# A change to a kernel

A Trainium2 kernel in Tile for eight cores. Each change is traced through the code before it is run; then its result is given, and at the end why.

## The inputs

From the reference program:

~~~python
D_MODEL = 1024
BATCH = 1
SEQ = 512
DEPTH = 2
GRID_W = 64
CTX_LEN = 256
HEAD_DIM = 64
NA_HEADS = 6
NA_WIN_R = 8
NA_WIN_C = 16
SG_GROUPS = 4
SG_CHUNK = 128
GQA_Q_HEADS = 6
GQA_KV_HEADS = 2
Q_BLOCK = 128
ROPE_THETA = 10000.0
D_A = NA_HEADS * HEAD_DIM
D_B = SG_GROUPS * HEAD_DIM
D_C = GQA_Q_HEADS * HEAD_DIM
D_MIX = D_A + D_B + D_C
D_KV_C = GQA_KV_HEADS * HEAD_DIM
IN_SIZES = (D_A, D_A, D_A, 2 * D_B, D_C, D_KV_C, D_KV_C)
D_IN = 3 * D_A + 2 * D_B + D_C + 2 * D_KV_C
D_FF = int(math.ceil(8 * D_MODEL / 3 / 256)) * 256
N_MOD = 6
ALPHA = (2 * DEPTH) ** 0.25
BETA = (8 * DEPTH) ** -0.25
LN_EPS = 1e-6
kernel_name = "hybrid_na_sgmlp_gqa_deepnorm_prefix"
_drawn_inputs = setup_float32
def setup_float32(seed: int = 0) -> dict:
    key = jax.random.key(0)
    ks = jax.random.split(key, 24)
    n = jax.random.normal
    f = jnp.float32
    return {
        "x": n(ks[0], (BATCH, SEQ, D_MODEL), f),
        "c": n(ks[1], (BATCH, D_MODEL), f),
        "ctx": n(ks[2], (BATCH, CTX_LEN, D_MODEL), f),
        "c_ctx": n(ks[3], (D_MODEL,), f),
        "w_mod": n(ks[4], (DEPTH, D_MODEL, N_MOD * D_MODEL), f) * (0.5 * D_MODEL ** -0.5),
        "b_mod": n(ks[5], (DEPTH, N_MOD * D_MODEL), f) * 0.02,
        "w_in": n(ks[6], (DEPTH, D_MODEL, D_IN), f) * D_MODEL ** -0.5,
        "rpb": n(ks[7], (DEPTH, NA_HEADS, 2 * NA_WIN_R - 1, 2 * NA_WIN_C - 1), f) * 0.02,
        "w_s": n(ks[8], (DEPTH, SG_GROUPS, SG_CHUNK, SG_CHUNK), f) * SG_CHUNK ** -0.5,
        "b_s": n(ks[9], (DEPTH, SG_GROUPS, SG_CHUNK), f) * 0.02,
        "g_sgu": 1.0 + 0.02 * n(ks[10], (DEPTH, D_B), f),
        "g_q": 1.0 + 0.02 * n(ks[11], (DEPTH, HEAD_DIM), f),
        "g_k": 1.0 + 0.02 * n(ks[12], (DEPTH, HEAD_DIM), f),
        "g_out": 1.0 + 0.02 * n(ks[13], (DEPTH, D_MIX), f),
        "w_o": n(ks[14], (DEPTH, D_MIX, D_MODEL), f) * (D_MIX ** -0.5 * BETA),
        "ln1_g": 1.0 + 0.02 * n(ks[15], (DEPTH, D_MODEL), f),
        "ln1_b": 0.02 * n(ks[16], (DEPTH, D_MODEL), f),
        "w_ffn_in": n(ks[17], (DEPTH, D_MODEL, 2 * D_FF), f) * D_MODEL ** -0.5,
        "w_ffn_out": n(ks[18], (DEPTH, D_FF, D_MODEL), f) * (D_FF ** -0.5 * BETA),
        "ln2_g": 1.0 + 0.02 * n(ks[19], (DEPTH, D_MODEL), f),
        "ln2_b": 0.02 * n(ks[20], (DEPTH, D_MODEL), f),
    }
def setup_float32(seed=0):
    import zlib
    import numpy as np
    out = dict(_drawn_inputs(seed))
    spreads = {}
    factors = {'b_mod': 3.26, 'rpb': 8.0, 'b_s': 8.0, 'g_sgu': 8.0, 'g_q': 8.0, 'g_k': 8.0, 'g_out': 8.0}
    for name, (base, spread) in spreads.items():
        noise = np.random.default_rng([zlib.crc32(name.encode()), seed]).standard_normal(out[name].shape)
        drawn = base * np.exp(spread * noise) if base else spread * noise
        out[name] = jnp.asarray(drawn.astype(out[name].dtype))
    for name, factor in factors.items():
        out[name] = (out[name] * factor).astype(out[name].dtype)
    return out
def setup_inputs():
    return {k: jnp.asarray(v).astype(jnp.bfloat16) for k, v in setup_float32(0).items()}
~~~

## The kernel

This version passes the check below. Parts that the changes do not touch are left out, as marked.

~~~python
import contextlib
import numpy as np
import concourse.bass as bass
from concourse import mybir
BF = mybir.dt.bfloat16
H = mybir.dt.float16
F32 = mybir.dt.float32
ALU = mybir.AluOpType
ACT = mybir.ActivationFunctionType
AX = mybir.AxisListType
G8 = [list(range(8))]
EPS = 1e-6
# ... lines 13 to 25 left out
def const_tables():
# ... lines 27 to 41 left out
    C = np.zeros((8, 96, 2, 2, 16), np.float32)
    S = np.zeros((8, 96, 2, 2, 16), np.float32)
    C[:, 64:] = 1.0
    C[:, :64, :, 0] = C[:, :64, :, 1] = cos.reshape(8, 64, 2, 16)
    S[:, :64, :, 0] = -sin.reshape(8, 64, 2, 16)
    S[:, :64, :, 1] = sin.reshape(8, 64, 2, 16)
    CS = np.stack([C.reshape(8, 96, 64), S.reshape(8, 96, 64)], 2)
    return J, mask, np.ascontiguousarray(CS)
def kernel(tc, ins, outs):
# ... lines 51 to 62 left out
    with (
        tc.sbuf_pool(name="cst", bufs=1) as cst,
        tc.sbuf_pool(name="wts", bufs=1) as wts,
        tc.sbuf_pool(name="act", bufs=1) as act,
        tc.sbuf_pool(name="wk", bufs=1) as wk,
        tc.psum_pool(name="psS", bufs=2) as psS,
        tc.psum_pool(name="psB", bufs=4) as psB,
        contextlib.ExitStack() as stack,
        contextlib.ExitStack() as stack2,
    ):
        def bank2(name):
            return psS.tile([128, 2, 512], F32, tag="S", name=name)
        def bank1(name, dt=F32):
            return psB.tile([128, 512 if dt == F32 else 1024], dt, tag="B", name=name)
        stack.enter_context(tc.manual_schedule(engines={mybir.EngineType.PE, mybir.EngineType.SP}))
        def gather(parts, stream=None):
            trig = []
            with tc.collective(replica_groups=G8, shared_outs=[p[0] for p in parts], sems=len(parts),
                               stream=stream) as cc:
                incs = []
                for (dst, src, pat), sem in zip(parts, cc.sems):
                    if pat is None:
                        incs.append(cc.remote_dma_broadcast_einops(dst, src, remote_sem=sem,
                                                                   rearrange="R P S F -> S P R F"))
                    else:
                        incs.append(cc.remote_dma_broadcast_einops(dst, src, remote_sem=sem, repeat=pat))
                    trig.append(cc.last_trigger)
                for (dst, src, pat), sem, inc in zip(parts, cc.sems, incs):
                    cc.wait_inc(sem, inc, acquire=[dst])
            return trig
        def after(dma, trig):
            tc.add_manual_dep(dma.ins, trig.ins.name, SYNC, reason="weights stream behind the exchange")
# ... lines 95 to 98 left out
        xtok = act.tile([96, 1024], BF, name="xtok", tag="big", bufs=5)
# ... lines 100 to 104 left out
        def load_wm(l, j):
            t = wts.tile([128, 8, 256], BF, name=f"wm{l}{j}", tag="wm", bufs=2)
# ... lines 107 to 112 left out
        def load_brow(l):
            ds = []
            for j in range(3):
                lj = l * 3 + j
                dst = brow[0][:] if lj == 0 else brow[1][2 * lj - 2:2 * lj, :]
                if lj:
                    ds.append(D.dma_start(out=dst, in_=ins["b_mod"][l, bass.ds(pid * 256 + j * 2048, 256)].rearrange(
# ... lines 120 to 160 left out
        def warm(bank, n):
            for _ in range(2 * n):
                mm(bank[:, 0:256], lhsT=ident[:], rhs=wz[:], start=True, stop=True)
        th = wk.tile([16, 2, 128], F32, tag="fa", bufs=2, name="th")
# ... lines 165 to 173 left out
        pt = bank1("pt", H)
# ... lines 175 to 178 left out
        def bias_cols(i):
            n = (2, 10)[i]
            pb = bank1(f"pb{i}", BF)
# ... lines 182 to 200 left out
        def mod_blocks(name, blocks, defer=False):
            nb = len(blocks)
            ps = bank1(f"pm{name}")
# ... lines 204 to 210 left out
            for bi, (l, j) in enumerate(blocks):
                c0 = l * 6 + j * 2
                ready = V.tensor_tensor(snd[:, bi * 2:bi * 2 + 2, :], pv[:, bi * 2:bi * 2 + 2, :],
                                bcol[:, c0:c0 + 2].unsqueeze(2).to_broadcast([128, 2, 2]), op=ALU.add)
            rcv = cst.tile([128, 8, nb * 4], F32, name=f"mr{name}")
            tr = gather([(rcv[:], snd[:].rearrange("p a v -> p (a v)"), "R p f -> S p R f")])
# ... lines 217 to 231 left out
        def load_small(l):
            ds = []
            ds.append(D.dma_start(out=wsr[0:64, l], in_=ins["w_s"][l, :, bass.ds(p2, 64), :].rearrange("g p q -> p g q")))
            ds.append(D.dma_start(out=wsr[64:96, l],
                                  in_=ins["w_s"][l, :, bass.ds(p4, 32), :].rearrange("g p q -> p g q")))
            with nc.allow_non_contiguous_dma(reason="small bias load"):
                ds.append(D.dma_start(out=bsr[0:64, l], in_=ins["b_s"][l, :, bass.ds(p2, 64)].rearrange("g p -> p g")))
                ds.append(D.dma_start(out=bsr[64:96, l], in_=ins["b_s"][l, :, bass.ds(p4, 32)].rearrange("g p -> p g")))
# ... lines 240 to 243 left out
        def ln_gen(u, n, name, box, bank=None, tg="", fine=False):
            sq = wk.tile([128, 8, n], BF, tag=f"sq{n}{tg}", name=f"sq{name}")
            V.tensor_tensor(sq[:], u, u, op=ALU.mult)
            yield
            st = bank(f"st{name}")[:, 0] if bank else bank1(f"st{name}")
# ... lines 249 to 251 left out
            for k in range(8):
                mm(sv[:, 1, :], lhsT=ones[:], rhs=sq[:, k], start=(k == 0), stop=(k == 7))
# ... lines 254 to 265 left out
            if fine:
                yield
            V.tensor_tensor(d[:], d[:], rs[:].unsqueeze(1).to_broadcast([128, 8, n]), op=ALU.mult)
            box.append(d[:])
        def postsum_gen(xin, ypsum, gE, n, name, box, bank=None, tg="", fine=False):
# ... lines 271 to 275 left out
            yield from ln_gen(u[:], n, name, box, bank, tg, fine)
# ... lines 277 to 285 left out
        def expand_mod(l, sc, sh, v):
            expand((f"m{sc}", l, v), mraw(l, sc, v))
            expand((f"m{sh}", l, v), mraw(l, sh, v))
# ... lines 289 to 291 left out
        def twonorm_gen(xdst, xin, ypsum, gE, n, ig, l, scE, shE, hdsts, name, bank=None, tg="", fine=False):
            box = []
            yield from postsum_gen(xin, ypsum, gE, n, name, box, bank, tg, fine)
            affine(xdst, box[0], (f"ln{ig // 2}g", l, 0), (f"ln{ig // 2}b", l, 0))
            if hdsts is not None:
                yield from ln_gen(xdst, n, f"h{name}", box, bank, tg, fine)
                affine(hdsts, box[1], scE, shE)
        def step(g):
            return next(g, StopIteration) is not StopIteration
        def fast(g):
            with tc.high_priority():
                return step(g)
        def lazy(g):
            while step(g):
                pass
        def drain(*gs):
            for g in gs:
                while fast(g):
                    pass
        biasb, wsx, wsc = [], [], []
        def bias_setup(l):
            pr_ = bank1(f"prr{l}", BF)
            tp(pr_[0:62, 0:24], rr[:, l, :], ident[0:24, 0:24])
            rT = cst.tile([62, 24], BF, name=f"rT{l}")
            V.tensor_copy(rT[:], pr_[0:62, 0:24])
            yield
            bb = cst.tile([128, 3, 8, 64], BF, name=f"bias{l}", tag="bias")
            biasb.append(bb)
            pbks = []
            for q in range(2):
                pbk = bank2(f"pbk{l}{q}")
                for ci in range(32):
                    cp = q * 32 + ci
                    mm(pbk[:, ci // 16, (ci % 16) * 24:(ci % 16) * 24 + 24],
                       lhsT=Jt[:, 63 - cp:127 - cp, :].rearrange("p x h -> p (x h)"), rhs=rT[:], start=True, stop=True)
                pbks.append(pbk)
                yield
            for q, pbk in enumerate(pbks):
                for b in range(2):
                    c0 = q * 32 + b * 16
                    V.tensor_tensor(
                        bb[:].rearrange("p a i c -> p (a i) c")[:, :, c0:c0 + 16],
                        pbk[:, b, 0:384].rearrange("p (c a) -> p a c", a=24),
                        maskt[:, c0:c0 + 16].unsqueeze(1).to_broadcast([128, 24, 16]), op=ALU.add)
                    yield
        h = act.tile([128, 8, 96], H, tag="h", bufs=2, name="h0")
        A.activation(bag[:, 2:3], bag[:, 1:2], ACT.Ln, bias=epsc[0:96])
        A.activation(bag[:, 3:4], bag[:, 2:3], ACT.Exp, scale=-0.5)
        xh0 = act.tile([96, 1024], H, tag="big", bufs=5, name="xh0")
        V.tensor_scalar(xh0[:], xtok[:], bag[:, 0:1], bag[:, 3:4], op0=ALU.subtract, op1=ALU.mult)
        pxh = bank1("pxh", H)
        warm(bank1("pwm"), 1)
        for k in range(8):
            tp(pxh[:, k * 96:(k + 1) * 96], xh0[:, k * 128:(k + 1) * 128], identh[0:96, 0:96])
        px = bank1("px", BF)
        for k in range(8):
            tp(px[:, k * 96:(k + 1) * 96], xtok[:, k * 128:(k + 1) * 128], ident[0:96, 0:96])
        xT = act.tile([128, 8, 96], H, tag="xT", bufs=2, name="xT0")
        xhT = wk.tile([128, 8, 96], H, tag="rB", bufs=2, name="xhT0")
        V.tensor_copy(xhT[:].rearrange("p k t -> p (k t)"), pxh[:, 0:768])
        cols_a()
        m0 = modg[0, 0]
        ks = 6
        for k in range(ks, 8):
            for v, (a, b) in enumerate(((0, 64), (64, 96))):
                A.activation(h[:, k, a:b], xhT[:, k, a:b], ACT.Identity, bias=m0[:, 0, v, k:k + 1], scale=m0[:, 1, v, k:k + 1])
        for half, op in ((1, ALU.mult), (0, ALU.add)):
            for v, (a, b) in enumerate(((0, 64), (64, 96))):
                V.tensor_tensor(h[:, 0:ks, a:b], (xhT if half else h)[:, 0:ks, a:b],
                                m0[:, half, v, 0:ks].unsqueeze(2).to_broadcast([128, ks, b - a]), op=op)
        A.copy(xT[:].rearrange("p k t -> p (k t)"), px[:, 0:768])
        ropeC, ropeS = [], []
        def rope_tables(l, e):
            rc = cst.tile([96, 8, 64], F32, name=f"rc{l}")
            rsn = cst.tile([96, 8, 64], F32, name=f"rsn{l}")
            ropeC.append(rc)
            ropeS.append(rsn)
            for i, (a, b) in ((1, (6, 8)), (0, (0, 6))):
                g8 = cst.tile([96, 2, 64], F32, name=f"g8{l}{i}", tag="g8", bufs=2)
                e.tensor_scalar(g8[:, 0, :], gqk[:, i, l, :], 1.0 if i else 0.125, None, op0=ALU.mult)
                gv4 = g8[:].rearrange("p w (a s f) -> p w a s f", a=2, s=2)
                for s in range(2):
                    e.tensor_copy(gv4[:, 1, :, s, :], gv4[:, 0, :, 1 - s, :])
                for t, w in ((rc, 0), (rsn, 1)):
                    e.tensor_tensor(t[:, a:b, :], CSt[:, w, :].unsqueeze(1).to_broadcast([96, b - a, 64]),
                                    g8[:, w, :].unsqueeze(1).to_broadcast([96, b - a, 64]), op=ALU.mult)
                yield
        tabs0 = rope_tables(0, V)
        step(tabs0)
        bdx = act.tile([128, 6, 128], H, name="bdx")
        bdc = act.tile([128, 3, 2, 64], H, name="bdc")
        P.memset(bdx[:], 0.0)
        P.memset(bdc[:], 0.0)
# ... lines 385 to 391 stand in the diff
                    next(g)
                except StopIteration as e:
                    return e.value
        def project_kv(*a):
            return drain_ret(kv_gen(*a))
        def kv_gen(l, p0, p1, name, gate=None, nw=0):
            w = win[l]
            n = p1 - p0
            pr_ = slice(p0, p1)
            if l not in gk:
                gk[l] = act.tile([128, 8, 4, 96], H, name=f"gk{l}", tag="gk")
                gvt[l] = act.tile([96, 8, 776], H, name=f"gv{l}", tag="gv")
            hh = h[:, :, p0:p1]
            tpos = dict(tile_position=(0, 64)) if p0 else {}
            pkv = bank1(f"pkv{name}")
            warm(pkv, nw)
            for k in range(8):
                mm(pkv[pr_, 0:256], lhsT=hh[:, k, :], rhs=w[:, k, 2048:2304], start=(k == 0), stop=(k == 7), **tpos)
            if p0 == 0:
                sh[l] = (wk.tile([96, 8, 64], H, tag="qr", name=f"qr{name}"),
                         wk.tile([96, 776], H, tag="vs", name=f"vs{name}"))
            qr, vs = sh[l]
            sfx = "c" if p0 else ""
            def rope_gen(src, h0, h1, dsts):
                nh = h1 - h0
                qk = wk.tile([96, 384 if p0 == 0 else 128], F32, tag="rB" + sfx, bufs=2, name=f"qk{name}{h0}")
                A.copy(qk[pr_, 0:nh * 64], src)
                sq = wk.tile([96, 384 if p0 == 0 else 128], F32, tag="rB" + sfx, bufs=2, name=f"qsq{name}{h0}")
                A.activation(sq[pr_, 0:nh * 64], src, ACT.Square)
                ss = wk.tile([96, 8], F32, tag="qss" + sfx, name=f"qss{name}{h0}")
                V.tensor_reduce(ss[pr_, 0:nh], sq[pr_, 0:nh * 64].rearrange("p (h c) -> p h c", c=64), axis=AX.X,
                                op=ALU.add)
                yield
                A.activation(ss[pr_, 0:nh], ss[pr_, 0:nh], ACT.Ln, scale=1.0 / 64, bias=epsc[pr_])
                A.activation(ss[pr_, 0:nh], ss[pr_, 0:nh], ACT.Exp, scale=-0.5)
                t1 = wk.tile([96, 384 if p0 == 0 else 128], F32, tag="rA" + sfx, bufs=2, name=f"t1{name}{h0}")
                t2 = wk.tile([96, 384 if p0 == 0 else 128], F32, tag="rA" + sfx, bufs=2, name=f"t2{name}{h0}")
                V.tensor_tensor(t1[pr_, 0:nh * 64], qk[pr_, 0:nh * 64],
                                ropeC[l][pr_, h0:h1, :].rearrange("p h c -> p (h c)"), op=ALU.mult)
                for s in range(2):
                    q5 = qk[pr_, 0:nh * 64].rearrange("p (h a s f) -> p (h a) s f", a=2, s=2, f=16)
                    t5 = t2[pr_, 0:nh * 64].rearrange("p (h a s f) -> p (h a) s f", a=2, s=2, f=16)
                    r5 = ropeS[l][pr_, h0:h1, :].rearrange("p h (a s f) -> p (h a) s f", a=2, s=2)
                    V.tensor_tensor(t5[:, :, s, :], q5[:, :, 1 - s, :], r5[:, :, s, :], op=ALU.mult)
                yield
                V.tensor_tensor(t1[pr_, 0:nh * 64], t1[pr_, 0:nh * 64], t2[pr_, 0:nh * 64], op=ALU.add)
                for a, b, dst in dsts:
                    V.tensor_tensor(dst, t1[pr_, a * 64:b * 64].rearrange("p (h c) -> p h c", c=64),
                                    ss[pr_, a:b].unsqueeze(2).to_broadcast([n, b - a, 64]), op=ALU.mult)
            rg = rope_gen(pkv[pr_, 0:128], 6, 8, [(0, 2, qr[pr_, 6:8, :])])
            step(rg)
            kT = wk.tile([128, 4, 96], H, tag=f"kT{p0}", name=f"kT{name}")
            pkz = bank1(f"pk{name}")
            for pr in range(3):
# ... lines 446 to 453 stand in the diff
            pvv = bank1(f"pvv{name}")
            for k in range(8):
# ... lines 456 to 461 stand in the diff
            if n == 96:
# ... lines 463 to 469 stand in the diff
        def project_q(l, p0, p1, name, qr, rope):
            project_qa(l, p0, p1, name)
            drain(project_qc(l, p0, p1, name, qr, rope))
        def project_qa(l, p0, p1, name):
            w = win[l]
            n = p1 - p0
            pr_ = slice(p0, p1)
            hh = h[:, :, p0:p1]
            if True:
                pqa = bank1(f"pqa{name}")
                for pr in range(3):
                    for k in range(8):
                        mm(pqa[:, pr * n:(pr + 1) * n], lhsT=w[:, k, pr * 128:(pr + 1) * 128],
                           rhs=hh[:, k, :], start=(k == 0), stop=(k == 7))
                qa3 = pqa[:, 0:3 * n].rearrange("p (a t) -> p a t", a=3)
                for hf in range(2):
                    r = slice(hf * 64, hf * 64 + 64)
                    A.activation(bdx[r, 0:3, hf:128:2], qa3[r, :, 0:64], ACT.Copy, scale=0.125)
                    if n == 96:
                        A.activation(bdc[r, :, 0, hf * 32:hf * 32 + 32], qa3[r, :, 64:96], ACT.Copy, scale=0.125)
        def project_qc(l, p0, p1, name, qr, rope):
            w = win[l]
            pr_ = slice(p0, p1)
            hh = h[:, :, p0:p1]
            if True:
                pqc = bank1(f"pqc{name}")
                for k in range(8):
                    mm(pqc[pr_, 0:384], lhsT=hh[:, k, :], rhs=w[:, k, 1664:2048], start=(k == 0), stop=(k == 7))
                yield from rope(pqc[pr_, 0:384], 0, 6, [(b * 3, b * 3 + 3, qr[pr_, 0:6, :].rearrange("p (a b) c -> p b a c", b=2)[:, b])
                                             for b in range(2)])
        def flip_q(l, p0, p1, name, qr):
            n = p1 - p0
            pr_ = slice(p0, p1)
            if True:
                pqt = bank1(f"pqt{name}", H)
                for i in range(3):
                    tp(pqt[:, i * n:(i + 1) * n], qr[pr_, 2 * i:2 * i + 2, :].rearrange("p a c -> p (a c)"),
                       identh[pr_, pr_])
                q3 = pqt[:, 0:3 * n].rearrange("p (a t) -> p a t", a=3)
                for hf in range(2):
                    r = slice(hf * 64, hf * 64 + 64)
                    V.tensor_copy(bdx[r, 3:6, hf:128:2], q3[r, :, 0:64])
                    if n == 96:
                        V.tensor_copy(bdc[r, :, 1, hf * 32:hf * 32 + 32], q3[r, :, 64:96])
        def project_z(l, p0, p1, name, vs, gate=None):
            w = win[l]
            n = p1 - p0
            pr_ = slice(p0, p1)
            hh = h[:, :, p0:p1]
            if True:
                z = wk.tile([96, 512], F32, tag="z", name=f"z{name}")
                z2 = wk.tile([96, 512], F32, tag="z2", name=f"z2{name}")
                z2s[l] = z2
                for a, b in ((256, 512), (0, 256)):
                    pz = bank1(f"pz{name}{a}")
                    for k in range(8):
                        mm(pz[pr_, a:b], lhsT=hh[:, k, :], rhs=w[:, k, 1152 + a:1152 + b], start=(k == 0), stop=(k == 7))
                    zz, z2z = z[pr_, a:b], z2[pr_, a:b]
                    A.copy(zz, pz[pr_, a:b])
                    A.activation(z2z, pz[pr_, a:b], ACT.Square)
                    yield
                    V.tensor_scalar(z2z, z2z, 0.044715, 1.0, op0=ALU.mult, op1=ALU.add)
                    V.tensor_tensor(z2z, z2z, zz, op=ALU.mult)
                    V.tensor_scalar(z2z, z2z, -25.0, None, op0=ALU.max)
                    yield
                    sigmoid(z2z, z2z, z2z, scale=1.5957691216057308)
                    yield
                    V.tensor_tensor(z2z, z2z, zz, op=ALU.mult)
                    if a:
                        bs_ = wk.tile([96, 6], F32, tag="bst", name=f"bst{name}")
                        V.bn_stats(bs_[pr_], z2z)
                        bg = wk.tile([96, 4], F32, tag="bag", name=f"bag{name}")
                        V.bn_aggr(bg[pr_, 0:2], bs_[pr_])
                        yield
                        A.activation(bg[pr_, 2:3], bg[pr_, 1:2], ACT.Ln, bias=epsc[pr_])
                        A.activation(bg[pr_, 3:4], bg[pr_, 2:3], ACT.Exp, scale=-0.5)
                        yield
                        vn = wk.tile([96, 256], H, tag="vn", name=f"vn{name}")
                        V.tensor_scalar(vn[pr_], z2z, bg[pr_, 0:1], bg[pr_, 3:4], op0=ALU.subtract, op1=ALU.mult)
                        V.tensor_tensor(vs[pr_, 520:776], vn[pr_], gsg[pr_, l, :], op=ALU.mult)
                        tr_s = gather([(gvt[l][pr_, :, 520:776], vs[pr_, 520:776], "R p f -> S p R f")], stream="sg")
                        if gate:
                            gate(tr_s)
                        yield
# ... lines 554 to 558 left out
        def load_ffn(l):
# ... lines 560 to 563 left out
            ds.append(D.dma_start(out=wfo[l][:, 0:2, :],
                                  in_=ins["w_ffn_out"][l, 0:256, :].rearrange("(k p) n -> p k n", p=128)))
            ds.append(D.dma_start(out=wfo[l][0:96, 2, :], in_=ins["w_ffn_out"][l, 256:352, :]))
            return ds
        def gate0(trig):
            ds = load_win(0, [(1664, 2048), (1408, 1664)])
            ds.append(D.dma_start(out=gsg[:], in_=ins["g_sgu"][:, :].unsqueeze(0).broadcast_to([96, NL, 256])))
            ds += load_win(0, [(1152, 1408)])
            ds += load_brow(0) + load_brow(1) + [load_wm(0, 1), load_wm(0, 2)] + load_vrow() + load_small(0)
            for d_ in ds:
                after(d_, trig[0])
        def gate_s(trig):
            global_tr.append(trig)
        global_tr = []
        vcol = cst.tile([128, 5, NL, 8], F32, name="vcol")
        def cols():
            pvv_ = bank1("pvv_", BF)
            tp(pvv_[:, 0:80], vrow[:], ident[0:80, 0:80])
            V.tensor_copy(vcol[:].rearrange("p a l k -> p (a l k)"), pvv_[:, 0:80])
        def spat_setup(l):
            wx = cst.tile([64, 2, 4, 64], BF, name=f"wsx{l}", tag="wsx")
            pwx = bank1(f"pwx{l}")
# ... lines 586 to 591 left out
            wsx.append(wx)
            if l == 0:
                wc = cst.tile([96, 4, 4, 32], BF, name=f"wsc{l}")
                pwc = bank1(f"pwc{l}")
# ... lines 596 to 601 left out
                wsc.append(wc)
        B0 = bias_setup(0)
        pj0 = project_kv(0, 0, 96, "j0", gate0, 4)
        drain(B0)
        project_qa(0, 0, 96, "j0")
        step(tabs0)
        z0 = project_z(0, 0, 96, "j0", pj0[2], gate_s)
        q0 = project_qc(0, 0, 96, "j0", pj0[0], pj0[1])
        def pv_(ob, PT, q0, qs, hd, u, l, tpos):
            vc0 = hd * 65 if u < 3 else 390 + (hd - 6) // 3 * 65
            for r in range(8):
                mm(ob, lhsT=PT[:, r, q0:q0 + qs[0]:qs[1]] if qs[1] > 1 else PT[:, r, q0:q0 + qs[0]],
                   rhs=gvt[l][:, r, vc0:vc0 + 65], start=(r == 0), stop=(r == 7), **tpos)
        def heads_of(u):
            return [(hf, 2 * u + hf if u < 3 else 6 + hf * 3 + (u - 3)) for hf in range(2)]
        def finish_gen(on, O, rows, c0, name):
            n = rows.stop - rows.start
            rden = wk.tile([96, 6], F32, tag="rden", bufs=2, name=f"rden{name}")
            Ov = O[rows, 0:390].rearrange("p (h c) -> p h c", c=65)
            V.reciprocal(rden[rows], Ov[:, :, 64])
            V.tensor_tensor(on[rows, c0:c0 + 384].rearrange("p (h c) -> p h c", c=64), Ov[:, :, 0:64],
                            rden[rows].unsqueeze(2).to_broadcast([n, 6, 64]), op=ALU.mult)
            yield
            yield from group_norm_gen(on, rows, c0, 384, name)
# ... lines 626 to 631 left out
        def group_norm_gen(on, rows, c0, width, name):
            junk = wk.tile([96, 384], BF, tag="junk", name=f"junk{name}")
            ssq = wk.tile([96, 2], F32, tag="ssq", bufs=2, name=f"ssq{name}")
            A.activation(junk[rows, 0:width], on[rows, c0:c0 + width], ACT.Square, accum_out=ssq[rows, 0:1])
            A.activation(ssq[rows, 1:2], ssq[rows, 0:1], ACT.Ln, scale=1.0 / width, bias=epsc[rows])
            A.activation(ssq[rows, 1:2], ssq[rows, 1:2], ACT.Exp, scale=-0.5)
            yield
            V.tensor_scalar(on[rows, c0:c0 + width], on[rows, c0:c0 + width], ssq[rows, 1:2], None, op0=ALU.mult)
        def attention_x(l, on, plan, nwarm=4):
# ... lines 641 to 643 left out
            def scores(u):
                ks = u if u < 3 else 3
                S = bank2(f"S{l}{u}")
                if u == 0:
                    warm(S[:, 0], nwarm)
                for b in range(2):
                    sp = S[:, b, 0:384]
                    mm(sp, lhsT=bdx[:, u, :], rhs=gk[l][:, b * 4:b * 4 + 4, ks, :], start=True, stop=(u >= 3))
# ... lines 652 to 654 left out
                Ss[u] = S
            def rowmax(u):
                mx = wk.tile([128, 1], F32, tag="mx", bufs=4, name=f"mx{l}{u}")
                V.tensor_reduce(mx[:], Ss[u][:, :, 0:384], axis=AX.XY, op=ALU.max, negate=True)
                mxs[u] = mx
            def expo(u):
                Pms[u] = wk.tile([128, 8, 96], H, tag="Pm", bufs=2, name=f"Pm{l}{u}")
                S, mx = Ss[u], mxs[u]
                A.activation(Pms[u][:].rearrange("p (b r) c -> p b (r c)", b=2), S[:, :, 0:384], ACT.Exp, bias=mx[:])
            def flip(u):
                pT = bank1(f"pT{l}{u}", H)
# ... lines 666 to 668 left out
            def unload(u, on_dve):
                PTs[u] = wk.tile([96, 8, 128], H, tag="PT", bufs=2, name=f"PT{l}{u}")
                (V.tensor_copy if on_dve else A.copy)(PTs[u][:].rearrange("p r q -> p (r q)"), pTs[u][0:96, :])
            def values(u):
                if u % 3 == 0:
                    Os[u // 3] = bank1(f"O{l}{u}")
# ... lines 675 to 679 left out
            for op in plan:
                if not isinstance(op, str):
                    op()
                elif op[0] == "C":
                    unload(int(op[1]), op[2] == "d")
                elif op[0] == "W":
                    nwb[0] += 1
                    warm(bank1(f"wb{l}{nwb[0]}"), int(op[1]))
                elif op[0] == "N":
                    step(fin[int(op[1])])
                else:
                    dict(S=scores, M=rowmax, E=expo, F=flip, V=values)[op[0]](int(op[1]))
        def attention_c(l, on):
# ... lines 693 to 695 left out
            def scores(gi):
                S = bank2(f"Sc{l}{gi}")[:, 0]
                for ui in range(2):
                    u = gi * 2 + ui
                    mm(S[ui * 64:ui * 64 + 64, 0:256], lhsT=bdc[:, u % 3, u // 3, :],
                       rhs=gk[l][:, :, u if u < 3 else 3, 64:96], start=True, stop=True, tile_position=(0, ui * 64))
                mx = wk.tile([128, 1], F32, tag="mx", bufs=4, name=f"mxc{l}{gi}")
                V.tensor_reduce(mx[:], S[:, 0:256], axis=AX.X, op=ALU.max, negate=True)
                A.activation(pc[gi][:, :, 64:96], S[:, 0:256].rearrange("p (r c) -> p r c", c=32), ACT.Exp, bias=mx[:])
            def flip(gi):
                pT = psS.tile([128, 2, 1024], H, tag="S", name=f"pTc{l}{gi}")[:, 0]
                for r in range(8):
                    tp(pT[0:96, r * 128:(r + 1) * 128], pc[gi][:, r, :], identh[:])
                PTs[gi] = wk.tile([96, 8, 128], H, tag="rB", bufs=2, name=f"PTc{l}{gi}")
# ... lines 710 to 717 left out
            yield
            flip(0)
            yield
            scores(1)
            values(0)
            yield
            flip(1)
            yield
            scores(2)
            values(1)
            yield
            flip(2)
            finish_heads(on, O2[:, 0], rows, 0, f"c{l}0")
            yield
# ... lines 732 to 734 left out
        def spat_in(l, rows):
            if rows.start == 0:
                vx = wk.tile([64, 2, 256], H, tag="vx", name=f"vx{l}")
                V.tensor_copy(vx[:], gvt[l][0:64, bass.ds((pidv // 2) * 2, 2), 520:776])
            else:
                vx = wk.tile([96, 4, 256], H, tag="vx", name=f"vcx{l}")
                V.tensor_copy(vx[64:96], gvt[l][64:96, bass.ds((pidv // 4) * 4, 4), 520:776])
            vin[l, rows.start] = vx
        def spatial(l, on, rows):
# ... lines 744 to 746 left out
            pmx = bank1(f"pmx{l}{rows.start}")
# ... lines 748 to 764 left out
            V.tensor_tensor(on[rows, 384:640], ms[rows], z2s[l][rows, 0:256], op=ALU.mult)
            group_norm(on, rows, 384, 256, f"s{l}{rows.start}")
        def merge_gen(l, on, rows, xin, dst, box, name, nw=0):
            n = rows.stop - rows.start
            v = rows.start // 64
            poT = bank1(f"poT{name}", H) if v == 0 else psS.tile([128, 2, 1024], H, tag="S", name=f"poT{name}")[:, 0]
            oT = wk.tile([128, 8, 64], H, tag="oT", name=f"oT{name}")
            if v == 0:
                py = [bank1(f"py{name}{b}") for b in range(2)]
# ... lines 774 to 776 left out
            wb = bank2(f"warm{name}")[:, 0] if nw else None
            for ka, kb in ((0, 5), (5, 8)) if v else ((0, 3), (3, 5), (5, 8)):
                for k in range(ka, kb):
                    if k == 3 and v == 0:
                        warm(bank1(f"wo{name}"), 3)
# ... lines 782 to 784 left out
                yield
# ... lines 786 to 789 left out
            warm(wb, nw // 2)
            h2 = act.tile([128, 2, 8, 32], H, tag="h2", bufs=2, name=f"h2{name}")
            np_ = n // 32
            def half(i):
                ts = slice(i * 32, i * 32 + 32)
                yv = [(b * 4, b * 4 + 4, py[b][:, 0:4 * n].rearrange("p (k t) -> p k t", k=4)[:, :, ts]) for b in range(2)]
                yield from twonorm_gen(dst[:, :, ts], xin[:, :, ts], yv, mcol(l, 2, v, 32), 32, 1, l, ("m4", l, v),
                                       ("m3", l, v), h2[:, i], f"{name}{i}", bank2 if v else None,
                                       "b" if i else "")
                t = act.tile([128, 8, 8, 32], H, tag="big", bufs=5, name=f"hall{name}{i}")
                box.append((t, gather([(t[:].rearrange("p r k t -> p r (k t)"), h2[:, i].rearrange("p k t -> p (k t)"),
                                        "R p f -> S p R f")], stream=f"h{i}")))
            subs = [half(i) for i in range(np_)]
            while subs:
                for g in list(subs):
                    if step(g):
                        warm(wb, nw // 2)
                        yield
                    else:
                        subs.remove(g)
            if v == 0:
                warm(wb if nw else bank1(f"wm{name}"), 9 if nw else 5)
        yrs, tr_y = {}, {}
        def ffn_in(l, hall, f, gT, name):
            m = FT[f]
            ab = bank1(f"ab{name}{f}")
# ... lines 816 to 819 left out
            ac = wk.tile([128, 256], F32, tag="fa", bufs=2, name=f"fa{name}{f}")
            V.tensor_scalar(ac[0:m], ab[0:m, 0:256], -40.0, None, op0=ALU.max)
            sg = wk.tile([128, 256], F32, tag="fs", bufs=2, name=f"fs{name}{f}")
# ... lines 823 to 825 left out
        def ffn_out(l, gT, name):
            ys = act.tile([128, 8, 8, 32], H, tag="big", bufs=5, name=f"ys{name}")
            for d2 in range(4):
                py = bank1(f"pf{name}{d2}")
# ... lines 830 to 837 left out
                if d2 == 1:
                    yield
            yr = act.tile([128, 8, 256], H, tag="big", bufs=5, name=f"yr{name}")
            tr_y[name] = gather([(yr[:], ys[:].rearrange("p s d t -> p s (d t)"), None)], stream="y")
            yrs[name] = yr
        gTs = {}
        def ffn_plan(l, srcs, plan, outs_):
            for op in plan:
                if not isinstance(op, str):
                    op() if callable(op) else step(op)
                elif op[0] == "o":
                    if op[1] not in outs_:
                        outs_[op[1]] = ffn_out(l, gTs[l, op[1]], f"{op[1]}{l}")
                    step(outs_[op[1]])
                else:
                    if op[1] == "0":
                        gTs[l, op[0]] = wk.tile([128, 3, 256], BF, tag="gT", bufs=2, name=f"gT{op[0]}{l}")
                    if True:
                        ffn_in(l, srcs[op[0]](), int(op[1]), gTs[l, op[0]], f"{op[0]}{l}")
        def post_gen(l, i, dst, x1, name, hdst=None, fine=False):
            sl = slice(i * 32, i * 32 + 32)
            ps = bank1(f"ysum{name}")
            for r in range(8):
                mm(ps[:, 0:256], lhsT=identh[:], rhs=yrs[name][:, r, :], start=(r == 0), stop=(r == 7))
            yv = [(0, 8, ps[:, 0:256].rearrange("p (k t) -> p k t", k=8))]
            yield from twonorm_gen(dst[:, :, sl], x1[:, :, sl], yv, mcol(l, 5, i // 2, 32), 32, 3, l,
                                   ("m1", l + 1, i // 2), ("m0", l + 1, i // 2),
                                   hdst[:, :, sl] if hdst is not None else None, f"q{name}", fine=fine)
        XR, CR = slice(0, 64), slice(64, 96)
        ons = act.tile([96, 1024], H, name="ons", tag="ons")
        mods_b_cols = None
        def mods_b():
            bias_cols(1)
            nonlocal mods_b_cols
            tr, mods_b_cols, _ = mod_blocks("b", [(0, 1), (0, 2)], True)
            ds = load_wo(0) + load_ffn(0) + load_small(1) + load_rr(1) + [load_wm(1, 0), load_wm(1, 1)]
            for d_ in ds:
                after(d_, global_tr[0][0])
        def late_setup():
            cols()
            spat_setup(0)
        stack2.close()
        Q, Z = lambda: step(q0), lambda: step(z0)
        attention_x(0, ons, [
            "S0", "M0", "E0", "S1", "M1", "E1", "W4", "F0", "C0d", "S2", "M2", "E2", "F1", "C1a", "W1", "V0", Q, Z, "W1",
            "F2", "C2d", "V1", Q, Z, Z, Q, "W2", Z, Z, Z, "V2", "W1", lambda: flip_q(0, 0, 96, "j0", pj0[0]), mods_b, "W3",
            "S3", "M3", "E3", "S4", "M4", "E4", Z, "N2", "N2", "N2", "W1", "F3", "C3a", "S5", "M5", "E5", Z, "W1", "V3", "F4",
            "C4d", Z, "W2", "V4", Z, late_setup, "F5", "C5a", lambda: spat_in(0, XR), "W1", "V5",
            lambda: spatial(0, ons, XR), "N5", "N5", "N5"])
        mods_b_cols()
        expand_ln(0, 0)
        expand_mod(0, 4, 3, 0)
        expand_mod(0, 4, 3, 1)
        expand_ln(0, 1)
        x1 = act.tile([128, 8, 96], H, tag="x1", name="x10")
        hx, hc = [], []
        def chain_x():
            yield from merge_gen(0, ons, XR, xT[:, :, XR], x1[:, :, XR], hx, "x0")
        def chain_c():
            yield from attention_c(0, ons)
            spatial(0, ons, CR)
            yield
            yield from merge_gen(0, ons, CR, xT[:, :, CR], x1[:, :, CR], hc, "c0")
        X, C = chain_x(), chain_c()
        nx = 0
        while fast(X):
            nx += 1
            if nx < 4 or nx % 2 == 0:
                step(C)
        for d_ in load_win(1, [(384, 768), (2048, 2304), (768, 1152), (0, 384), (1664, 2048), (1152, 1664)]):
            after(d_, hx[1][1][0])
        xN = act.tile([128, 8, 96], H, tag="xT", bufs=2, name="xT1")
        h1 = act.tile([128, 8, 96], H, tag="h", bufs=2, name="h1")
        def mods_c():
            mod_blocks("c", [(1, 0), (1, 1)])
            expand_mod(1, 1, 0, 0)
            expand_mod(1, 1, 0, 1)
            after(load_wm(1, 2), hx[1][1][0])
        def late_wo():
            wo1 = load_wo(1)
            after(wo1[0], hc[0][1][0])
            after(wo1[1], hc[0][1][0])
        FC = lambda: fast(C)
        outs_ = {}
        bs1 = bias_setup(1)
# ... lines 923 to 929 stand in the diff
        kv_done = []
# ... lines 931 to 967 stand in the diff
        expand_mod(1, 4, 3, 0)
        expand_ln(1, 1)
        on2 = act.tile([96, 1024], H, name="on2", tag="ons")
# ... lines 971 to 977 stand in the diff
        hx = []
        drain(merge_gen(1, on2, XR, xN[:, :, XR], x2[:, :, XR], hx, "x1o", 4))
        allw = wts.tile([128, 8, 2304], BF, name="allw", tag="win")
        xF = act.tile([128, 8, 64], H, tag="xT", bufs=2, name="xF")
        def final(i, nm):
            sl = slice(i * 32, i * 32 + 32)
            yield from post_gen(1, i, xF, x2, nm)
            yield
            pf = bank1(f"pfin{i}", H)
            for k in range(8):
                tp(pf[0:32, k * 128:(k + 1) * 128], xF[:, k, sl], identh[:])
            fin = act.tile([32, 1024], BF, name=f"fin{i}", tag="big", bufs=5)
            V.tensor_copy(fin[:], pf[0:32, :])
            allx = allw[0:32, :, i * 1024:(i + 1) * 1024]
            gather([(allx, fin[:], "R p f -> S p R f")], stream="o")
            D.dma_start(out=out[0].rearrange("(r i p) d -> i p r d", p=32, i=2)[i], in_=allx)
        Pa = final(0, "a1")
        ffn_plan(1, dict(a=lambda: hx[0][0], b=lambda: hx[1][0]), [
            "a0", "a1", "a2", "b0", "b1", "oa", "b2", "oa", "ob", "ob"], {})
        Pb = final(1, "b1")
        fast(Pa)
        fast(Pa)
        warm(bank1("wf1"), 4)
        fast(Pb)
        drain(Pa)
        warm(bank1("wf2"), 2)
        drain(Pb)
~~~

## The check

Each version is built for the chip and then run in the instruction-level simulator with its race detector on. The run must end, and the outputs must be finite and agree with the reference within bounds. A version can fail by a data race, a semaphore race, a deadlock, NaN or inf, wrong values, a read of memory that it has not written, or a refusal by the build. The simulator fills memory that was never written with NaN and refuses most reads of bytes that still belong to an earlier tile. Tile gives a tile its slot at its first write; tiles of one tag take their slots in the order in which the code first writes them, while other ready work may be reordered; a deadlock over slots is found when the kernel is built. The race detector takes semaphore waits and drains, with what follows from them, as order. Queue order serves between TensorE's matmuls and transposes, except in the row-tile case below; on another engine it does not order a compute instruction's write after an earlier compute instruction's read, whatever the distance. It also counts as data races, when nothing orders them, two engines on one PSUM bank and 32-partition quadrant, reads included; two matmuls from different row tiles of one tiling mode into one bank and quadrant; and two Pool instructions in which different Q7 cores both read or both write the same 16 partitions, the cores being counted from each operand's start partition. A wait on an engine's compute instruction covers its earlier compute instructions. Most reads of SBUF or PSUM bytes last written under another tensor's name are refused, padding included.

## Change 1, to the kernel above

~~~diff
--- before.py
+++ after.py
@@ -385,7 +385,7 @@
         pc = [act.tile([128, 8, 96], H, name=f"pc{i}") for i in range(3)]
         for t in pc:
             P.memset(t[:], 0.0)
-        gk, gvt, z2s, sh = {}, {}, {}, {}
+        gk, gvt, z2s, sh, pjs = {}, {}, {}, {}, {}
         def drain_ret(g):
             while True:
                 try:
@@ -446,8 +446,9 @@
                 for k in range(8):
                     mm(pkz[:, pr * n:(pr + 1) * n], lhsT=w[:, k, 384 + pr * 128:384 + (pr + 1) * 128],
                        rhs=hh[:, k, :], start=(k == 0), stop=(k == 7))
-            yield
-            drain(rg)
+            pjs[name] = qr, rope_gen, vs
+            yield
+            step(rg)
             A.copy(kT[:, 0:3, 0:n], pkz[:, 0:3 * n].rearrange("p (a t) -> p a t", a=3))
             vaug = vs[:, 0:520].rearrange("p (h c) -> p h c", c=65)
             V.memset(vaug[pr_, :, 64:65], 1.0)
@@ -456,6 +457,8 @@
                 mm(pvv[pr_, 0:384], lhsT=hh[:, k, :], rhs=w[:, k, 768:1152], start=(k == 0), stop=(k == 7), **tpos)
             A.copy(vaug[pr_, 6:8, 0:64], pkv[pr_, 128:256].rearrange("p (h c) -> p h c", c=64))
             A.copy(vaug[pr_, 0:6, 0:64], pvv[pr_, 0:384].rearrange("p (h c) -> p h c", c=64))
+            yield
+            drain(rg)
             pkt = bank1(f"pkt{name}", H)
             tp(pkt[:, 0:n], qr[pr_, 6:8, :].rearrange("p a c -> p (a c)"), identh[pr_, pr_])
             V.tensor_copy(kT[:, 3, 0:n], pkt[:, 0:n])
@@ -463,7 +466,7 @@
                 kp = (gk[l][:].rearrange("p r a t -> p r (a t)"), kT[:].rearrange("p a t -> p (a t)"), "R p f -> S p R f")
             else:
                 kp = (gk[l][:, :, :, p0:p1], kT[:, :, 0:n], "R p a t -> S p R a t")
-            trig = gather([kp, (gvt[l][pr_, :, 0:520], vs[pr_, 0:520], "R p f -> S p R f")], stream="kv")
+            trig = gather([kp, (gvt[l][pr_, :, 0:520], vs[pr_, 0:520], "R p f -> S p R f")], stream=f"kv{p0}")
             if gate:
                 gate(trig)
             return qr, rope_gen, vs
@@ -923,7 +926,7 @@
         Pa, Pb = post_gen(0, 0, xN, x1, "a0", h1), post_gen(0, 1, xN, x1, "b0", h1, True)
         ffn_plan(0, dict(a=lambda: hx[0][0], b=lambda: hx[1][0], c=lambda: hc[0][0]), [
             C, "a0", C, "a1", "a2", FC, lambda: drain(rope_tables(1, P)), "b0", FC, "b1", FC, "oa", mods_c, FC, "b2", FC,
-            "oa", lambda: drain(C), "ob", "ob", late_wo, Pa, lambda: warm(bank1("wfc"), 3), "c0", "c1", Pa,
+            "oa", lambda: drain(C), "ob", "ob", late_wo, Pa, lambda: warm(bank1("wfc"), 3), "c0", "c1", Pa, bs1,
             lambda: mod_blocks("d", [(1, 2)]), "c2", Pb, lambda: drain(Pa)], outs_)
         h = h1
         Pc = post_gen(0, 2, xN, x1, "c0", h1, True)
@@ -931,37 +934,46 @@
         kvx = kv_gen(1, 0, 64, "x1", None)
         stack3 = contextlib.ExitStack()
         stack3.enter_context(tc.manual_schedule(engines={mybir.EngineType.DVE, mybir.EngineType.Activation}))
-        ffn_plan(0, {}, ["oc", Pb, "oc", Pb, bs1], outs_)
+        ffn_plan(0, {}, ["oc", "oc"], outs_)
         for d_ in load_ffn(1):
             after(d_, tr_y["c0"][0])
         h = h1
         step(Pb)
         step(bs1)
         step(bs1)
+        step(Pb)
+        step(Pb)
         step(bs1)
-        lazy(Pb)
         warm(bank1("wq0"), 2)
         step(Pc)
-        step(bs1)
+        lazy(Pb)
         warm(bank1("wq1"), 2)
         step(Pc)
         step(bs1)
         step(Pc)
         step(kvx)
+        step(bs1)
         step(Pc)
-        pjx = drain_ret(kvx)
+        step(kvx)
         project_qa(1, 0, 64, "x1")
+        pjx = pjs["x1"]
         q1 = project_qc(1, 0, 64, "x1", pjx[0], pjx[1])
         z1 = project_z(1, 0, 64, "x1", pjx[2], lambda tr: after(tr[0], kv_done[0][1]))
-        warm(bank1("wq2"), 2)
         lazy(Pc)
-        project_kv(1, 64, 96, "c1", kv_done.append, 2)
         step(q1)
+        kvc = kv_gen(1, 64, 96, "c1", kv_done.append, 1)
+        step(kvc)
+        drain(kvx)
+        step(kvc)
+        drain(kvc)
+        step(q1)
+        drain(q1)
+        step(z1)
+        flip_q(1, 0, 64, "x1", pjx[0])
         drain(bs1)
         step(z1)
         spat_setup(1)
-        step(q1)
-        drain(q1)
+        step(z1)
         step(z1)
         stack3.close()
         expand_ln(1, 0)
@@ -971,7 +983,7 @@
         Q, Z = lambda: step(q1), lambda: step(z1)
         with tc.manual_schedule(engines={mybir.EngineType.DVE, mybir.EngineType.Activation}):
             attention_x(1, on2, [
-                "S0", "M0", "S1", "E0", lambda: flip_q(1, 0, 64, "x1", pjx[0]), Z, "M1", Z, Z, Z, "E1", "F0", "C0d", "S2", "F1", "M2", "C1a", "V0", "E2", "S3", "F2", "M3",
+                "S0", "M0", "S1", "E0", Z, "M1", Z, "E1", "F0", "C0d", "S2", "F1", "M2", "C1a", "V0", "E2", "S3", "F2", "M3",
                 Z, "C2d", "V1", "E3", Z, "S4", "V2", "N2", "M4", "F3", Z, "C3a", "N2", "E4", "S5", "N2", Z, "F4", "M5", "C4d",
                 "V3", "E5", "F5", "V4", "C5a", lambda: spat_in(1, XR), "V5", "N5", lambda: spatial(1, on2, XR), "N5", "N5"])
         x2 = act.tile([128, 8, 96], H, tag="x1", name="x11")
~~~

### Trace

1. The diff in order.
   - `pjs` is a new dict.
   - In `kv_gen`, `pjs[name] = qr, rope_gen, vs` is set before the first yield. After that yield `step(rg)` replaces `drain(rg)`.
   - A second `yield` and `drain(rg)` now stand after the `vaug` copies and before `pkt`.
   - The gather's stream becomes `f"kv{p0}"`.
   - `bs1` gets its first step inside the earlier `ffn_plan`. The later plan drops `Pb`, `Pb` and `bs1`.
   - The section under `stack3` is reordered. It holds two `step(kvx)`, `project_qa`, `pjx = pjs["x1"]`, `lazy(Pc)`, `step(q1)`, `kvc`, `step(kvc)`, `drain(kvx)`, then the rest of `kvc`, `q1` and `z1`. `flip_q` moves here.
   - The attention plan loses `flip_q` and two `Z`.
   - Tags touched include `rB`, `rA`, `qss`, their "c" forms, `qr`, `vs`, `kT0`, `kT64`, PSUM tags `B` and `S`.

2. Does `pjs["x1"]` exist when it is read? The first `step(kvx)` runs from the top of `kv_gen` to the first yield, and `pjs[name]` is set just before that yield. `sh[1]` is filled on the same step because `p0 == 0`. Layer 0 goes through `drain_ret`, which calls `next` until `StopIteration`, so the extra yield costs nothing there. This name is sound.

3. Is the rope finished in pieces consistently? `rope_gen` has two yields.
   - The first `step(rg)` writes `qk`, `sq` and `ss`.
   - The second runs `Ln` and `Exp` on `ss`, then fills `t1` and `t2`.
   - The drain adds `t2` to `t1` and writes `dst` from `t1` and `ss[pr_, a:b]`.

   `pkt` transposes `qr[pr_, 6:8, :]` after the drain, so the K heads are written before they are read, and `kT[:, 3]` precedes the gather.

4. The streams: layer 0 uses "kv0", layer 1 x uses "kv0" and layer 1 c uses "kv64". In layer 1 the x gather writes `gk[l][:, :, :, 0:64]` and the c gather writes columns 64:96. The destinations are disjoint, and `gvt` rows 0:64 and 64:96 are disjoint too. Each gather takes its own `cc.sems`. How the builder treats a stream is not printed. Nothing printed makes the two collide.

5. `kv_done`: the z1 gate reads `kv_done[0][1]` at its sixth step, the one that traces the gather. Four `step(z1)` calls come after `drain(kvc)`, and the plan's `Z` calls come later still. `kvc` has appended its triggers by then. No `IndexError` arises.

6. `bs1`: step 1 writes `rT`. The next two steps take the two `S` slots with `pbk10` and `pbk11`. The next three steps do three of the four adds, and `drain(bs1)` does the last. No other `bank2` call stands between, since `C` was drained in the earlier plan and its `psS` tiles precede. The `S` tag is satisfied before `attention_x(1)`.

7. Slots of the single-buffer tags across the reordered section. The pool is `tc.sbuf_pool(name="wk", bufs=1)`, and `ss = wk.tile([96, 8], F32, tag="qss" + sfx, name=f"qss{name}{h0}")` names no `bufs`. So "qss" has one slot of 32 bytes a partition. For `kvx`, `p0 == 0`, so `sfx` is empty. `pjx[1]` is this same closure, so the `rope` that `q1` calls also uses "qss", while `kvc` uses "qssc". Can two "qss" tiles be live at once?

8. Trace of "qss" in code order, under `stack3`, which sets a manual schedule for DVE and Activation.
   - First `step(kvx)`: `V.tensor_reduce(ss[pr_, 0:nh], ...)` writes `qssx16`, which takes the slot.
   - Second `step(kvx)`: `A.activation(ss ..., ACT.Ln)` and `ACT.Exp`, and `t1`, `t2`. `qssx16` stays live, since its last read is the final `V.tensor_tensor(dst, ..., ss[pr_, a:b]...)`, which lies past the second yield of `rope_gen`.
   - `project_qa` and `lazy(Pc)` do not touch "qss".
   - `step(q1)`: `pqc` matmuls, then `rope(pqc, 0, 6, ...)`. It writes `qkx10` and `qsqx10` and reaches `V.tensor_reduce` into `qssx10`, a second tile of tag "qss".
   - `step(kvc)`, then `drain(kvx)`: here the last read of `qssx16` is traced.

9. Could the slot be freed earlier? A slot comes back only after all accessors of the tile, and the last one is the DVE multiply in `drain(kvx)`. In code order it stands behind the DVE reduce in `step(q1)`. On a DVE held to manual order, the reduce cannot be passed. So the reduce waits for the slot, the slot waits for the multiply, and the multiply waits behind the reduce. `drain(kvx)` goes through `fast`, hence `tc.high_priority()`, but priority does not reorder an engine that is under `manual_schedule`. `stack3.close()` comes only after the `z1` steps, so the region covers both instructions.

10. Did the order before the change have this overlap? There `pjx = drain_ret(kvx)` ran the whole K rope, the last read of `qssx16` included, before `q1` was made. The single slot was then free at `step(q1)`. The early return through `pjs` removes exactly that ordering.

11. The other rope tags at the same point. `rB` has two slots: `qkx16` and `qsqx16` are last read in the second `step(kvx)`, so `qkx10` and `qsqx10` can follow. `rA` has two slots held by `t1x16` and `t2x16` until `drain(kvx)`. The q1 rope first writes its own `t1` in the `step(q1)` after `drain(kvc)`, so that order holds. `qr` and `vs` are shared tiles rather than new ones. `kT0` and `kT64` are separate tags. Only "qss" closes a cycle.

12. PSUM at the same point: `pkvx1` is last read by the `vaug` copies in the second `step(kvx)`, and `pkx1` by the `kT` copy there. `pvvx1` ends in the same step. So tag `B`, with four slots, holds only short-lived banks around `pqc`. The Trainium skill's bank × quadrant rule meets no new uncovered pair here.

13. Forecast: the cycle on the one "qss" slot is fixed by trace order on DVE and does not depend on timing. It would be met while the build allocates slots, ahead of any simulated run. No race, wrong value or unwritten read found above competes with it. The expected first failure is a deadlock reported at build.

Verdict before the run: it deadlocks (chance of passing: 4 in 100).

### Result

The version deadlocked.

~~~text
concourse.bass_interp.DeadlockException: Deadlock detected!
Tile qssx10_2524 (needed by I-2525, InstTensorReduce from kernel.py::422) is waiting for a slot of tag 'qss' of pool 'wk' (bufs=1); all of that tag's slots are held by qssx16_2403.
If the tiles on a line above must be live at the same time, raise bufs= for their tag or give some of them another tag.
Core 0, ins I-2542, InstTensorReduce from kernel.py::422 deadlocked waiting for instruction I-2525, InstTensorReduce from kernel.py::422 to start in instruction I-2542
Core 0, ins I-2569, InstTensorTensor from kernel.py::437 deadlocked waiting for instruction I-2542, InstTensorReduce from kernel.py::422 to start in instruction I-2569
Core 0, ins I-2570, InstTensorTensor from kernel.py::439 deadlocked waiting for instruction I-2569, InstTensorTensor from kernel.py::437 to complete in instruction I-2570
Core 0, ins I-2572, InstMatmult from kernel.py::463 deadlocked waiting for instruction I-2570, InstTensorTensor from kernel.py::439 to complete in instruction I-2572
Core 0, ins I-2573, InstTensorCopy from kernel.py::464 deadlocked waiting for instruction I-2572, InstMatmult from kernel.py::463 to complete in instruction I-2573
Core 0, ins I-2573, InstTensorCopy from kernel.py::464 deadlocked waiting for instruction I-2570, InstTensorTensor from kernel.py::439 to start in instruction I-2573
Core 0, ins I-2576, InstRemoteDMABroadcastHostgenTriggerAnt from kernel.py::88 deadlocked waiting for instruction I-2573, InstTensorCopy from kernel.py::464 to complete in instruction I-2576
Core 0, ins I-2577, InstRemoteDMABroadcastHostgenTriggerAnt from kernel.py::88 deadlocked waiting for instruction I-2576, InstRemoteDMABroadcastHostgenTriggerAnt from kernel.py::88 to start in instruction I-2577
Core 0, ins I-2578, InstRemoteWaitInc from kernel.py::91 deadlocked waiting for instruction I-2576, InstRemoteDMABroadcastHostgenTriggerAnt from kernel.py::88 to complete in instruction I-2578
C
~~~

## Trying a fix

Steps 7 to 9 found this fault: the one "qss" slot is held by qssx16_2403 while qssx10_2524 needs it for the reduce I-2525, with Vector held in code order. The repair can let both live at once; a tag per `h0` adds one slot and keeps the new order of steps.

~~~diff
--- before.py
+++ after.py
@@ -419,5 +419,5 @@
                 sq = wk.tile([96, 384 if p0 == 0 else 128], F32, tag="rB" + sfx, bufs=2, name=f"qsq{name}{h0}")
                 A.activation(sq[pr_, 0:nh * 64], src, ACT.Square)
-                ss = wk.tile([96, 8], F32, tag="qss" + sfx, name=f"qss{name}{h0}")
+                ss = wk.tile([96, 8], F32, tag=f"qss{sfx}{h0}", name=f"qss{name}{h0}")
                 V.tensor_reduce(ss[pr_, 0:nh], sq[pr_, 0:nh * 64].rearrange("p (h c) -> p h c", c=64), axis=AX.X,
                                 op=ALU.add)
~~~

The K rope and the Q rope get separate slots, so I-2525 no longer waits for the multiply in `drain(kvx)`. The extra slot is 32 bytes a partition before padding. By that point both `rB` tiles of the K rope are read, and `rA` is free before the second `step(q1)`. The remaining risk is a fault hidden behind the deadlock: the two gathers on streams "kv0" and "kv64", or a slot in the reordered z1 part. Chance of passing: 77 in 100.

The patched version passed the check.

The pass confirms that a slot of its own for the Q rope's `ss` frees the cycle, and that the two streams and the reordered z1 part hide no fault that this check finds; the patched version was not run on a chip. It cures the fault, adds no order and keeps the change whole, for one more small slot. `bufs=2` on the tag is another place to mend, or `drain(kvx)` ahead of the first `step(q1)`, which would give up that overlap.

## Why change 1 failed

The rule that decides the case is Tile's release rule: a slot comes back only after all accessors of its tile. It bites here because DVE is under `manual_schedule` and follows the code order, so a last reader traced behind the waiting write cannot run ahead of it. Before the change, `pjx = drain_ret(kvx)` ran the K rope to its end before `q1` was made.

On a chip. The build stops while the instructions are being ordered, so no program exists and nothing reaches a chip.

The trace in hindsight. Steps 7 to 9 decided it. One detail of step 11 is false: `qsqx16` is last read by the reduce in the first `step(kvx)`, and only `qkx16` is read in the second; its conclusion that "rB" does not block still holds. Step 9's claim that "priority does not reorder an engine" under `manual_schedule` rested on builder behaviour that is not printed; the message's chain fits it. Step 9 also passed over the kvc reduce, likely I-2542, that lies between the blocked reduce and the add. Step 4 left open how the builder treats a stream; the patched version keeps both stream names and passed, so they cause no fault that the check finds.

To carry over. When a generator is suspended earlier so that another use of the same closure starts before it ends, check each tag in it whose slots are all held when the next tile comes. Where that tile's first write is on an engine held to code order, what that engine runs of the accesses that free its slot, and of all that they wait for, must be traced before that write.
